# A change to a kernel

A Trainium2 kernel in raw Bass. Each change is traced through the code before it is run; then its result is given, and at the end why.

## The inputs

From the reference program:

~~~python
D_MODEL = 1024
BATCH = 1
SEQ = 256
DEPTH = 1
D_MIX = D_MODEL
ATTN_WIDTH = D_MIX // 2
HGRN_WIDTH = D_MIX - ATTN_WIDTH
ATTN_HEAD_DIM = 64
N_Q_HEADS = ATTN_WIDTH // ATTN_HEAD_DIM
N_KV_HEADS = 2
KV_WIDTH = N_KV_HEADS * ATTN_HEAD_DIM
WINDOW = 128
ATTN_BLOCK = 128
HGRN_HEAD_DIM = 128
N_HGRN_HEADS = HGRN_WIDTH // HGRN_HEAD_DIM
HGRN_CHUNK = 64
N_EXPERTS = 32
TOP_K = 4
D_EXPERT = D_MODEL
SWIGLU_LIMIT = 7.0
SWIGLU_ALPHA = 1.702
LN_EPS = 1e-5
RMS_EPS = 1e-6
DEEPNORM_ALPHA = (2.0 * DEPTH) ** 0.25
DEEPNORM_BETA = (8.0 * DEPTH) ** -0.25
IN_WIDTHS = (ATTN_WIDTH, KV_WIDTH, KV_WIDTH, HGRN_WIDTH, HGRN_WIDTH, HGRN_WIDTH, HGRN_WIDTH, HGRN_WIDTH)
IN_COLS = sum(IN_WIDTHS)
IN_SPLITS = tuple(int(c) for c in np.cumsum(IN_WIDTHS)[:-1])
kernel_name = 'hymba_swa_hgrn2_moe_encoder'
_drawn_inputs = setup_inputs
def setup_inputs(seed: int = 0) -> dict:
    key = jax.random.key(seed)
    ks = jax.random.split(key, 20)
    f32 = jnp.float32
    nrm = lambda k, shape, sc: jax.random.normal(k, shape, f32) * sc
    col_scale = jnp.concatenate([
        jnp.full((w,), sc, f32) for w, sc in zip(
            IN_WIDTHS, (1.0, 1.0, DEEPNORM_BETA, 1.0, DEEPNORM_BETA, 1.0, 1.0, 1.0))])
    return {
        'x': nrm(ks[0], (BATCH, SEQ, D_MODEL), 1.0),
        'emb_ln_g': 1.0 + nrm(ks[1], (D_MODEL,), 0.02),
        'emb_ln_b': nrm(ks[2], (D_MODEL,), 0.02),
        'w_in': nrm(ks[3], (DEPTH, D_MODEL, IN_COLS), D_MODEL ** -0.5) * col_scale,
        'attn_sink': nrm(ks[4], (DEPTH, N_Q_HEADS), 0.5),
        'hgrn_lb_logits': nrm(ks[5], (2, DEPTH + 1, HGRN_WIDTH), 0.1),
        'hgrn_norm_g': 1.0 + nrm(ks[6], (DEPTH, HGRN_WIDTH), 0.02),
        'w_out': nrm(ks[7], (DEPTH, D_MIX, D_MODEL), D_MIX ** -0.5 * DEEPNORM_BETA),
        'ln1_g': 1.0 + nrm(ks[8], (DEPTH, D_MODEL), 0.02),
        'ln1_b': nrm(ks[9], (DEPTH, D_MODEL), 0.02),
        'w_router': nrm(ks[10], (DEPTH, D_MODEL, N_EXPERTS), D_MODEL ** -0.5),
        'b_router': nrm(ks[11], (DEPTH, N_EXPERTS), 0.01),
        'w_up': nrm(ks[12], (DEPTH, N_EXPERTS, D_MODEL, 2 * D_EXPERT), D_MODEL ** -0.5),
        'b_up': nrm(ks[13], (DEPTH, N_EXPERTS, 2 * D_EXPERT), 0.01),
        'w_down': nrm(ks[14], (DEPTH, N_EXPERTS, D_EXPERT, D_MODEL), D_EXPERT ** -0.5 * DEEPNORM_BETA),
        'b_down': nrm(ks[15], (DEPTH, N_EXPERTS, D_MODEL), 0.01),
        'ln2_g': 1.0 + nrm(ks[16], (DEPTH, D_MODEL), 0.02),
        'ln2_b': nrm(ks[17], (DEPTH, D_MODEL), 0.02),
    }
def setup_inputs(seed=0):
    import zlib
    import numpy as np
    out = dict(_drawn_inputs(seed))
    spreads = {}
    factors = {'attn_sink': 4.59,
     'hgrn_norm_g': 4.64,
     'b_router': 2.935,
     'b_up': 8.0,
     'b_down': 8.0,
     'ln2_g': 2.864,
     'ln2_b': 2.874}
    for name, (base, spread) in spreads.items():
        noise = np.random.default_rng([zlib.crc32(name.encode()), seed]).standard_normal(out[name].shape)
        drawn = base * np.exp(spread * noise) if base else spread * noise
        out[name] = __import__('jax').numpy.asarray(drawn.astype(out[name].dtype))
    for name, factor in factors.items():
        out[name] = (out[name] * factor).astype(out[name].dtype)
    return out
~~~

## The kernel

This version passes the check below. Parts that the changes do not touch are left out, as marked.

~~~python
from contextlib import ExitStack
import concourse.bass as bass
from concourse import mybir
F32 = mybir.dt.float32
F32R = mybir.dt.float32r
BF16 = mybir.dt.bfloat16
I32 = mybir.dt.int32
U32 = mybir.dt.uint32
ALU = mybir.AluOpType
ACT = mybir.ActivationFunctionType
AX_X = mybir.AxisListType.X
P = 128
# ... lines 13 to 21 left out
def counted(eng, sem):
    state = {"n": 0}
    def tick(ins):
        state["n"] += 1
        ins.then_inc(sem, 1)
    def settle():
        eng.wait_ge(sem, state["n"])
    def link(ins):
        tick(ins)
        settle()
    return link, tick, settle, state
def encoder_layer(nc, x, emb_ln_g, emb_ln_b, w_in, attn_sink, hgrn_lb_logits, hgrn_norm_g, w_out,
                  ln1_g, ln1_b, w_router, b_router, w_up, b_up, w_down, b_down, ln2_g, ln2_b, out):
    D = x.shape[2]
    KT = D // P
    TT = x.shape[1] // P
# ... lines 38 to 59 left out
    with ExitStack() as ctx:
        def sb(name, shape, dt=F32):
            return ctx.enter_context(nc.sbuf_tensor(name, shape, dt))
        def sem(name):
            return ctx.enter_context(nc.semaphore(name))
        bank = [ctx.enter_context(nc.psum_tensor(f"bank{i}", [P, 512], F32)) for i in range(8)]
        with nc.sbuf_tensor("ring_r", [P, CHUNKS, CW], F32R) as ring_r, \
                nc.sbuf_tensor("wbuf_r", [P, WBUF // 2, 4096], F32R) as wbuf_r, \
                nc.sbuf_tensor("hT_r", [P, KT, TOK], F32R), \
                nc.sbuf_tensor("X_r", [P, TT, D], F32R), \
                nc.sbuf_tensor("tail_r", [P, 4 * NH * TOK + 2 * TT * D], F32R) as tail_r:
# ... lines 71 to 96 left out
        glu, lin, sig = (wbuf[:, 0, o:o + 512] for o in (1536, 3072, 3584))
        act_ = sig
        X = sb("X", [P, TT, D])
# ... lines 100 to 109 left out
        h_high, h_low = (tail_r[:, o:o + KT * TOK].rearrange("p (k n) -> p k n", k=KT) for o in (2 * NH * TOK, 4 * NH * TOK + 2 * D))
        def w_high(u):
            return halves_r[:, 6 + (u - SPLIT[0]) % 4, :]
        def w_low(u):
            return wbuf_r[:, u % WBUF // 2, u % 2 * 2048:(u % 2 + 1) * 2048]
        tail_mem = sb("tail_mem", [P, 4 * NH * TOK + 2 * TT * D])
        lncat = tail_mem[:, 4 * NH * TOK:]
        lnp = lncat[:, 0:2 * D].rearrange("p (i n) -> p i n", i=2)
        ln2p = wbuf[:, 1, 0:2 * D].rearrange("p (i n) -> p i n", i=2)
        kpad = lnp[:, 0, :].rearrange("p (g o n) -> p g o n", g=NG, o=2)
        attT = lncat[:, 2 * D:3 * D].rearrange("p (k n) -> p k n", n=TOK)
        rec = lncat[:, 3 * D:4 * D].rearrange("p (t n) -> p t n", t=TT)
        mixa = tail_mem[:, 0:4 * NH * TOK]
        qhT = mixa[:, 0:1024]
        ih = mixa[:, 3072:4096].rearrange("p (t n) -> p t n", t=TT)
        gz = mixa[:, 2048:3072].rearrange("p (t n) -> p t n", t=TT)
        qaT = mixa[:, 1024:2048].rearrange("p (j n) -> p j n", j=HQ // 2)
        BUFS = CHUNKS + 4
        FIXED = NE - 2
        FIRST_DOUBLE = 6
        va = sb("va", [P, TT, P])
        ident = sb("ident", [P, P])
        ident_a = sb("ident_a", [P, P])
        ones = sb("ones", [P, P])
        below = sb("below", [P, P])
        maskF = sb("maskF", [P, P])
        maskB = sb("maskB", [P, P])
        dist = sb("dist", [P, TT, TOK])
        iota_s = sb("iota_s", [P, 2, SLOTS])
        part = sb("part", [P, 1])
        epsc = sb("epsc", [P, 2])
        warm = sb("warm", [P, 1])
        normg = sb("normg", [P, HW])
        wr = sb("wr", [P, KT, NE])
        br = sb("br", [P, NE])
        sink = sb("sink", [P, HQ])
        rows = sb("rows", [32, P])
        ln1rows = sb("ln1rows", [2 * KT, P])
        embT = sb("embT", [P, 2, KT])
        lnT = sb("lnT", [P, 2, KT])
        gb = sb("gb", [P, 2, NE])
        gmean = sb("gmean", [P, NE])
        lbt = sb("lbt", [P, 2, 2, NH])
        lb = sb("lb", [P, 2, NH])
        oml = sb("oml", [P, 2, NH])
        lbs = sb("lbs", [P, 2, NH])
        lbe = sb("lbe", [P, 2, 2, NH])
        st = sb("st", [P, TT, 2, 6])
        mv = sb("mv", [P, TT, 2])
        rstd = sb("rstd", [P, TT])
        mx = sb("mx", [P, QPG])
        nm, den, es, rden = (sb(n, [P, 2, QPG]) for n in ("nm", "den", "es", "rden"))
        decay = sb("decay", [P, 2, NH * NC])
        ssq = sb("ssq", [P, TT, NH])
        rr = sb("rr", [P, TT, NH])
        lg = sb("lg", [P, TT, NE])
        m8 = sb("m8", [P, TT, 8])
# ... lines 167 to 172 stand in the diff
        gate = sb("gate", [P, TT, NE])
        key = sb("key", [P, TT, NE])
        cnt = sb("cnt", [NE, 8])
        esel = sb("esel", [P, NPASS])
        base = sb("base", [NE, NPASS])
        plan = sb("plan", [1, NPASS + 2], I32)
        xg = dist[:, :, :].rearrange("p t n -> p (t n)")
        wtmp = dist[:, 0, :].rearrange("p (k e) -> p k e", k=KT)
        bsel = sb("bsel", [P, SLOTS], BF16)
        trio = sb("trio", [P, NE])
        putT = sb("putT", [P, TOK])
# ... lines 184 to 190 stand in the diff
                 "y_normed stored dve_step act_step pool_step tail_step").split()
        s = {n: sem(n) for n in names}
        win_in = [sem(f"win_in{i}") for i in range(WBUF)]
        proj_read = [sem(f"proj_read{i}") for i in range(len(GROUPS))]
        job_read = [sem(f"job_read{i}") for i in range(4)]
        chunk_in = [sem(f"chunk_in{i}") for i in range(BUFS)]
        BATCH = [(t, g) for t in range(TT) for g in range(NG)]
        def two(kind, b):
            return [(kind, b, 0), (kind, b, 1)]
        def two_of(name):
            return [("proj", name, 0), ("proj", name, 1)]
        STEPS = [("hT", 0, 0), ("hT", 0, 1), ("first", 0, 0), ("hT", 1, 0), ("hT", 1, 1), ("first", 0, 1), ("first", 1, 0)]
        STEPS += [("first", 1, 1), ("proj", "qa", 1), ("proj", "kv", 0)] + two_of("zf0") + two("score", 0) + two("score", 1)
        STEPS += two_of("zf1") + two("pT", 0) + two("score", 2)
        STEPS += two_of("qh") + two("pT", 1) + two("score", 3)
        STEPS += [("proj", "ih", 0), ("pv", 0, 0), ("proj", "ih", 1)] + two("pT", 2) + two("kpT", 0)
        STEPS += [("proj", "zg", 0)] + two("kpT", 1) + two("aT", 0) + two("aT", 1) + [("lnT", 0, 0)] + two("pT", 3)
        STEPS += [("proj", "zg", 1), ("pv", 1, 0), ("kv", 0, 0), ("kv", 1, 0)]
        STEPS += [("kv", 0, 1), ("kv", 1, 1), ("mix", 1, (0, 0)), ("kv", 0, 2), ("kv", 1, 2), ("mix", 1, (0, 1)), ("gsum", 0, 0)]
        STEPS += [("o", 0, 0), ("mix", 0, (0, 0)), ("mix", 0, (0, 1)), ("catT", 2, 0), ("o", 1, 0)]
        STEPS += [("mix", 0, (1, 0)), ("catT", 3, 0), ("mix", 0, (1, 1)), ("mix", 1, (1, 0)), ("mix", 1, (1, 1))]
        STEPS += two("x1T", 0) + two("x1T", 1) + two("logit", 0) + two("logit", 1)
        jobs = [x for x in STEPS if x[0] not in ("first", "proj", "mix", "logit")]
        J = {j: n for n, j in enumerate(jobs)}
        def job_is_done(eng, j):
            eng.wait_ge(s["job_done"], J[j] + 1)
        def job_is_read(eng, j):
            eng.wait_ge(job_read[J[j] % 4], J[j] // 4 + 1)
        def job_bank(j):
            return bank[J[j] % 4]
        def read(ins, j):
            ins.then_inc(job_read[J[j] % 4], 1)
        rank_bank = (bank[1], bank[6])
        def proj_bank(name, i):
            return bank[4 + 2 * (GI[name] % 2) + i]
        def kpt(d):
            return hg[d]["Dl"].rearrange("p (t n) -> p t n", t=TT)
        def a_of(d):
            return hg[d]["A"][:, 0:TT * NH * HG_CHUNK].rearrange("p (t h n) -> p t h n", t=TT, h=NH)
        def unit_is_done(eng, name, half=1):
            eng.wait_ge(s["proj_done"], UI[name, half if (name, 1) in UI else 0] + 1)
        def tiles_of(ap, c):
            return ap.rearrange("p (h c n) -> p c h n", h=2, c=2)[:, c]
        def pair(name, c):
            return proj_bank(name, c)[:, :].rearrange("p (h n) -> p h n", h=2)
        def chunk_of(d, i):
            return i if d == 0 else NC - 1 - i
        w_in_v = w_in[0].rearrange("(k p) n -> p k n", p=P)
        w_out_v = w_out[0].rearrange("(k p) n -> p k n", p=P)
        up_v = w_up[0].rearrange("e (j p a) n -> e j p (a n)", p=P, a=4)
        dn_v = w_down[0].rearrange("e (p a) n -> e p (a n)", p=P)
        x_v = x[0].rearrange("(t p) n -> p t n", p=P)
        out_v = out[0].rearrange("(t p) n -> p t n", p=P)
        block = ctx.enter_context(nc.Block())
        ring8, wbuf8 = (m[:, :, :].rearrange("p c n -> p (c n)") for m in (ring, wbuf))
        def buffer(n, units=1):
# ... lines 247 to 293 left out
        def _(sp):
            for t in range(TT):
                sp.dma_start(X[:, t, :], x_v[:, t, :]).then_inc(s[f"x_in{t}"], 16)
# ... lines 297 to 337 left out
            sp.wait_ge(s["mix_done"], 2 * TT)
            load_chunk(sp, 7)
            sp.wait_ge(s["job_done"], J["catT", 3, 0] + 1)
            sp.wait_ge(s["x1_ready"], 2 * TT)
# ... lines 342 to 353 left out
            for i, v in enumerate((ln2_g, ln2_b)):
                sp.dma_start(ln2p[:, i, :], v[0].partition_broadcast(P)).then_inc(s["ln2_in"], 16)
# ... lines 356 to 368 left out
            for t in range(TT):
                for n in range(2):
                    w = slice(n * D // 2, (n + 1) * D // 2)
                    sp.wait_ge(s["y_normed"], 2 * t + n + 1)
                    sp.dma_start(out_v[:, t, w], X[:, t, w]).then_inc(s["stored"], 16)
            sp.wait_ge(s["stored"], 16 * 2 * TT)
        @block.gpsimd
        def _(pool):
# ... lines 377 to 379 left out
            const(g.memset(epsc[:, 0:1], LN_EPS))
            const(g.memset(epsc[:, 1:2], RMS_EPS))
# ... lines 382 to 414 left out
        def _(act):
            a = nc.scalar
            link, tick, settle, _ = counted(act, s["act_step"])
# ... lines 418 to 420 left out
            def ln_std(n, t):
                act.wait_ge(s["var_ready"], 2 * n + t + 1)
                a.activation(rstd[:, t:t + 1], mv[:, t, 1:2], ACT.Sqrt, bias=epsc[:, 0:1]).then_inc(s["std_ready"], 1)
            def preload(f):
                link(a.activation(warm[:, :], epsc[:, 0:1], f))
# ... lines 426 to 430 left out
            preload(ACT.Sqrt)
            ln_std(0, 0)
            act.wait_ge(s["hT_params"], 1)
            for t in range(TT):
                if t == 1:
                    ln_std(0, 1)
                job_is_done(act, ("hT", t, 0))
                for k in range(4):
                    ins = a.activation(hT[:, k, t * P:(t + 1) * P], job_bank(("hT", t, 0))[:, k * P:(k + 1) * P],
                                       ACT.Identity, bias=embT[:, 1, k:k + 1], scale=embT[:, 0, k:k + 1])
                    if k < 3:
                        tick(ins)
                    if k == 2:
                        settle()
                read(ins, ("hT", t, 0))
            def high(u):
# ... lines 447 to 449 left out
                a.copy(w_high(u), w_raw(u)).then_inc(s["w_high_ready"], 1)
            high(1)
            for i in range(2):
                for t in range(TT):
                    job_is_read(act, ("hT", t, i))
                a.copy(h_high[:, 4 * i:4 * i + 4, :], hT[:, 4 * i:4 * i + 4, :]).then_inc(s["h_high_ready"], 1)
# ... lines 456 to 462 left out
            for i, g in enumerate((ln1_g, ln1_b)):
                act.dma_start(ln1rows[i * KT:(i + 1) * KT, :], g[0].rearrange("(k p) -> k p", p=P)).then_inc(s["ln1rows_in"], 16)
            act.wait_ge(s["lbm_ready"], 1)
            a.activation(lbe[:, :, :, :], lbe[:, :, :, :], ACT.Exp).then_inc(s["lb_exp"], 1)
            def sig_gate(d):
                name = f"zf{d}"
                unit_is_done(act, name)
                tick(a.activation(tiles_of(hg[d]["k"], 0), pair(name, 0), ACT.Sigmoid))
# ... lines 471 to 474 left out
            def exps(d):
                act.wait_ge(s["exps_in"], 2 * d + 1)
                a.activation(hg[d]["qrel"], hg[d]["A"], ACT.Exp).then_inc(s["k_ready"], 1)
                a.activation(hg[d]["krel"], hg[d]["A"], ACT.Exp, scale=-1.0).then_inc(s["k_ready"], 1)
# ... lines 479 to 481 left out
            def probs(b):
                act.wait_ge(s["mx_ready"], b + 1)
                for j in range(QPG):
                    sc = score[b % 2][:, j * TOK:(j + 1) * TOK]
                    tick(a.activation(sc, sc, ACT.Exp, bias=nm[:, b % 2, j:j + 1], scale=DH ** -0.5,
                                      accum_out=den[:, b % 2, j:j + 1]))
                settle()
# ... lines 489 to 514 left out
            tick(a.copy(tiles_of(q4, 0), pair("qa", 0)))
# ... lines 516 to 542 left out
            preload(ACT.Sqrt)
            for t in range(TT):
                job_is_done(act, ("o", t, 0))
                for h in range(NH):
                    w = slice(h * P, (h + 1) * P)
                    ins = a.activation(scanm[:, t * HW + h * P:t * HW + (h + 1) * P], job_bank(("o", t, 0))[:, w], ACT.Square,
                                       accum_out=ssq[:, t, h:h + 1])
                    tick(ins)
                settle()
                a.activation(rr[:, t, :], ssq[:, t, :], ACT.Sqrt, bias=epsc[:, 1:2], scale=1.0 / P).then_inc(s["rms_std"], 1)
# ... lines 553 to 556 left out
            ln_std(1, 0)
            turned("x1T", 0, 0)
            turned("x1T", 0, 1)
            turned("x1T", 1, 0)
            turned("x1T", 1, 1)
            ln_std(1, 1)
            preload(ACT.Exp)
            act.wait_ge(s["top_ready"], 1)
            for t in range(TT):
                a.activation(g4[:, t, :], m8[:, t, 0:TOPK], ACT.Exp, bias=nm0[:, t:t + 1],
                             accum_out=gs[:, t:t + 1]).then_inc(s["g4_ready"], 1)
            def tokens_out(p):
                act.wait_ge(s["gath_done"], p + 1)
                a.copy(xg, bank[0][:, :]).then_inc(s["xg_ready"], 1)
            def tokens_in(p):
                act.wait_ge(s["xT_ps"], p + 1)
                a.copy(xT.rearrange("p (c i) s -> p i c s", c=2),
                       bank[1][:, :].rearrange("p (i c s) -> p i c s", i=4, c=2)).then_inc(s["xT_ready"], 1)
            def activated(p):
                for n in range(2):
                    act.wait_ge(s["glu_ready"], 2 * p + n + 1)
                    w = slice(n * 256, n * 256 + 256)
                    a.activation(sig[:, w], glu[:, w], ACT.Sigmoid, scale=SIG_ALPHA).then_inc(s["sig_ready"], 1)
            def summed(used, b=2):
                act.wait_ge(s["chunk_used"], used)
                a.copy(ysb, bank[b][:, :]).then_inc(s["y_ready"], 1)
            def act_turned(p):
                act.wait_ge(s["actT_ps"], p + 1)
                a.copy(actT, bank[3][:, :]).then_inc(s["actT_ready"], 1)
            def gates_turned(p, b=2):
                act.wait_ge(s["put_ps"], p + 2)
                a.copy(putT[:, :], bank[b][:, 0:TOK]).then_inc(s["put_ready"], 1)
            def expert_pass(p):
                activated(p)
                summed(p * CHUNKS + used(down_at(-1, DNC - 1)))
                tokens_out(p + 1)
                act_turned(p)
                tokens_in(p + 1)
                gates_turned(p)
            tokens_out(0)
            tokens_in(0)
            preload(ACT.Sigmoid)
            act.wait_ge(s["plan_ready"], 3)
            act.wait_ge(s["bias_in"], 32)
            act.sem_inc(s["put_ready"], 1)
            act.sem_inc(s["y_ready"], 1)
            last_pass = act.value_load(plan[0:1, NPASS + 1:NPASS + 2], min_val=NE - 1, max_val=NPASS - 2)
            activated(0)
            gates_turned(0)
            tokens_out(1)
            act_turned(0)
            tokens_in(1)
            with act.Fori(1, last_pass) as p:
                expert_pass(p)
            activated(last_pass)
            preload(ACT.Sqrt)
            summed(last_pass * CHUNKS + used(down_at(-1, DNC - 1)))
# ... lines 614 to 621 stand in the diff
            link, tick, settle, vstate = counted(dve, s["dve_step"])
            def norm_stats(src, t):
                for h in range(2):
                    tick(v.bn_stats(st[:, t, h, :], src[:, t, h * 512:(h + 1) * 512]))
                settle()
                v.bn_aggr(mv[:, t, :], st[:, t, :, :]).then_inc(s["var_ready"], 1)
            def turned(kind, t, i):
                job_is_done(dve, (kind, t, i))
                read(v.tensor_copy(hT[:, 4 * i:4 * i + 4, t * P:(t + 1) * P],
                                   job_bank((kind, t, i))[:, :].rearrange("p (k n) -> p k n", k=4)), (kind, t, i))
            def centred(t):
                dve.wait_ge(s["std_ready"], t + 1)
                link(v.reciprocal(rstd[:, t:t + 1], rstd[:, t:t + 1]))
                v.tensor_scalar(X[:, t, :], X[:, t, :], mv[:, t, 0:1], rstd[:, t:t + 1], ALU.subtract,
                                ALU.mult).then_inc(s["h_ready"], 1)
            def scaled_out(t):
                job_is_done(dve, ("hT", t, 1))
                for k in range(4):
                    ins = v.tensor_scalar(hT[:, 4 + k, t * P:(t + 1) * P], job_bank(("hT", t, 1))[:, k * P:(k + 1) * P],
                                          embT[:, 0, 4 + k:5 + k], embT[:, 1, 4 + k:5 + k], ALU.mult, ALU.add)
                    if k < 3:
                        tick(ins)
                    if k == 2:
                        settle()
                read(ins, ("hT", t, 1))
            dve.wait_ge(s["x_in0"], 16)
            norm_stats(X, 0)
            centred(0)
            dve.wait_ge(s["lb_ps"], 1)
            v.tensor_copy(embT[:, :, :], bank[7][:, 16:32].rearrange("p (m k) -> p m k", m=2)).then_inc(s["hT_params"], 1)
            dve.wait_ge(s["x_in1"], 16)
            norm_stats(X, 1)
            dve.wait_ge(s["hT_params"], 1)
            scaled_out(0)
            centred(1)
            tick(v.tensor_copy(lbt[:, :, :, :], bank[7][:, 0:16].rearrange("p (d i h) -> p d i h", d=2, i=2)))
            settle()
            scaled_out(1)
            def low(u):
                dve.wait_ge(s["w_high_ready"], u - SPLIT[0] + 1)
                v.tensor_tensor(w_low(u), w_raw(u), w_high(u).bitcast(F32), ALU.subtract).then_inc(s["w_low_ready"], 1)
            low(1)
            for i in range(2):
                dve.wait_ge(s["h_high_ready"], i + 1)
                for t in range(TT):
                    job_is_read(dve, ("hT", t, i))
                k4 = slice(4 * i, 4 * i + 4)
                v.tensor_tensor(h_low[:, k4, :], hT[:, k4, :], h_high[:, k4, :].bitcast(F32),
                                ALU.subtract).then_inc(s["h_low_ready"], 1)
            low(2)
            def embedded(t):
                link(v.tensor_tensor(X[:, t, :], X[:, t, :], lnp[:, 0, :], ALU.mult))
                link(v.tensor_tensor(X[:, t, :], X[:, t, :], lnp[:, 1, :], ALU.add))
            link(v.tensor_tensor(lbs[:, :, :], lbt[:, :, 0, :], lbt[:, :, 1, :], ALU.max))
            v.tensor_tensor(lbe[:, :, :, :], lbt[:, :, :, :],
                            lbs[:, :, :].unsqueeze(2).broadcast_to([P, 2, 2, NH]), ALU.subtract).then_inc(s["lbm_ready"], 1)
            dve.wait_ge(s["consts"], CONSTS)
            link(v.tensor_tensor(trio[:, :], ident[:, 0:NE], ident[:, NE:2 * NE], ALU.add))
            link(v.tensor_tensor(trio[:, :], trio[:, :], ident[:, 2 * NE:3 * NE], ALU.add))
# ... lines 681 to 687 left out
            link(v.tensor_tensor(lbs[:, :, :], lbe[:, :, 0, :], lbe[:, :, 1, :], ALU.add))
            link(v.reciprocal(lbs[:, :, :], lbs[:, :, :]))
            link(v.tensor_tensor(lb[:, :, :], lbe[:, :, 0, :], lbs[:, :, :], ALU.mult))
            link(v.tensor_scalar(oml[:, :, :], lb[:, :, :], -1.0, 1.0, ALU.mult, ALU.add))
# ... lines 692 to 694 left out
            for g in range(NG):
                for o in range(2):
                    tick(v.tensor_copy(kpad[o * DH:(o + 1) * DH, g, o, :], proj_bank("kv", 0)[g * DH:(g + 1) * DH, 0:TOK]))
            tick(v.tensor_copy(va[:, :, :], proj_bank("kv", 1)[:, 0:TOK].rearrange("p (t n) -> p t n", t=TT)))
            settle()
# ... lines 700 to 702 left out
            def bias_rest(r, n):
                dve.wait_ge(s["bup_split"], 2 * n - 1)
                v.tensor_tensor(braw[r, :], braw[r, :], bsplit16[r, :], ALU.subtract).then_inc(s["bias_left"], 1)
            def cseq(ap):
                return ap.rearrange("p (c n) -> p c n", n=HG_CHUNK)
            def gates(d):
                dve.wait_ge(proj_read[GI[f"zf{d}"]], 1)
                B = hg[d]
                for h in range(NH):
                    w = slice(h * TOK, (h + 1) * TOK)
                    tick(v.tensor_scalar(B["qe"][:, w], B["k"][:, w], oml[:, d, h:h + 1], lb[:, d, h:h + 1], ALU.mult, ALU.add))
                settle()
                v.tensor_scalar(B["k"], B["qe"], -1.0, 1.0, ALU.mult, ALU.add).then_inc(s["logf_ready"], 1)
            def rescaled(d):
# ... lines 717 to 719 left out
                link(v.tensor_tensor_scan(B["C"][:, way], scanm, B["C"][:, way], 0.0, ALU.mult, ALU.add))
# ... lines 721 to 723 left out
                v.tensor_tensor(cseq(B["A"]), C3, C3[:, :, ref:ref + 1].broadcast_to(shape),
                                ALU.subtract).then_inc(s["exps_in"], 1)
                v.tensor_tensor(cseq(B["Dl"]), C3[:, :, last:last + 1].broadcast_to(shape), C3,
                                ALU.subtract).then_inc(s["exps_in"], 1)
            def q_in():
                unit_is_done(dve, "qh")
                tick(v.tensor_copy(tiles_of(qhT, 0), pair("qh", 0)))
                tick(v.tensor_copy(tiles_of(qhT, 1), pair("qh", 1)))
                settle()
                dve.sem_inc(proj_read[GI["qh"]], 1)
            def scaled(d):
# ... lines 735 to 737 left out
                tick(v.tensor_copy(decay[:, d, :], cseq(B["qe"])[:, :, last]))
# ... lines 739 to 741 left out
                tick(v.memset(a_of(d), 0.0))
                settle()
                v.tensor_tensor(B["qe"], B["qe"], qhT, ALU.mult).then_inc(s["S_ready"], 1)
            def scores(b):
# ... lines 746 to 748 left out
                for h in range(2):
                    job_is_done(dve, ("score", b, h))
                    for q in range(2):
                        head = g * QPG + 2 * q + h
                        slope = 2.0 ** (-8.0 * (head + 1) / HQ)
                        ins = v.scalar_tensor_tensor(
                            out=score[b % 2][:, (2 * q + h) * TOK:(2 * q + h + 1) * TOK], in0=dist[:, t, :],
                            scalar=slope * DH ** 0.5, in1=job_bank(("score", b, h))[:, q * TOK:(q + 1) * TOK],
                            op0=ALU.mult, op1=ALU.add)
                        if q == 0:
                            tick(ins)
                    read(ins, ("score", b, h))
                settle()
# ... lines 762 to 766 left out
                link(v.tensor_tensor(es[:, b % 2, :], sink[:, g * QPG:(g + 1) * QPG], mx[:, :], ALU.subtract))
                v.tensor_scalar(nm[:, b % 2, :], mx[:, :], -1.0, None, ALU.mult).then_inc(s["mx_ready"], 1)
            def shared(b):
                dve.wait_ge(s["prob_ready"], b + 1)
                link(v.tensor_tensor(den[:, b % 2, :], den[:, b % 2, :], es[:, b % 2, :], ALU.add))
# ... lines 772 to 782 left out
            def states(d, i):
# ... lines 784 to 787 left out
                else:
                    job_is_read(dve, ("kv", d, i - 1))
                    for h in range(NH):
                        w = slice(h * P, (h + 1) * P)
                        ins = v.scalar_tensor_tensor(out=S(d, i)[:, w], in0=S(d, i - 1)[:, w],
                                                     scalar=decay[:, d, h * NC + c:h * NC + c + 1], in1=ps[:, w],
                                                     op0=ALU.mult, op1=ALU.add)
                        if h < NH - 1:
                            tick(ins)
# ... lines 797 to 813 left out
            tick(v.tensor_copy(ih[:, 0, :], proj_bank("ih", 0)[:, :]))
# ... lines 815 to 826 left out
            tick(v.tensor_reduce(gb[:, 1, :], wtmp.rearrange("p k e -> p e k"), AX_X, ALU.add))
            link(v.tensor_tensor(wr[:, :, :], wr[:, :, :], each(0), ALU.mult))
            link(v.tensor_reduce(gb[:, 0, :], wr[:, :, :].rearrange("p k e -> p e k"), AX_X, ALU.add))
            dve.sem_inc(s["gsum_in"], 1)
# ... lines 831 to 843 left out
            tick(v.tensor_tensor(br[:, :], gsum[:, NE:2 * NE], br[:, :], ALU.add))
            link(v.tensor_scalar(gmean[:, :], gsum[:, 0:NE], 1.0 / D, None, ALU.mult))
            dve.sem_inc(job_read[J["gsum", 0, 0] % 4], 1)
            v.tensor_tensor(wr[:, :, :], wr[:, :, :], gmean[:, :].unsqueeze(1).broadcast_to([P, KT, NE]),
                            ALU.subtract).then_inc(s["router_in"], 1)
            for t in range(TT):
                dve.wait_ge(s["rms_std"], t + 1)
                link(v.reciprocal(rr[:, t, :], rr[:, t, :]))
                for h in range(NH):
                    tick(v.scalar_tensor_tensor(
# ... lines 854 to 856 left out
                settle()
# ... lines 858 to 862 left out
            def summed(t, n):
                dve.wait_ge(s["mix_done"], 2 * t + n + 1)
                w = slice(n * 512, n * 512 + 512)
                v.scalar_tensor_tensor(out=X[:, t, w], in0=X[:, t, w], scalar=DEEP_ALPHA, in1=bank[4 + 2 * t + n][:, :],
                                       op0=ALU.mult, op1=ALU.add).then_inc(s["pre_ready"], 1)
                dve.wait_ge(s["pre_ready"], 2 * t + n + 1)
                tick(v.bn_stats(st[:, t, n, :], X[:, t, w]))
            def spread(t):
                settle()
                v.bn_aggr(mv[:, t, :], st[:, t, :, :]).then_inc(s["var_ready"], 1)
                dve.wait_ge(s["var_ready"], TT + t + 1)
            aside = wbuf[:, 0, 3072:4096]
            def centred_on(t, n):
# ... lines 876 to 878 left out
                tick(v.scalar_tensor_tensor(out=aside[:, w] if t == 0 else X[:, t, w], in0=X[:, t, w], scalar=mv[:, t, 0:1],
                                            in1=lnp[:, 0, w], op0=ALU.subtract, op1=ALU.mult))
            def inverted(t):
                dve.wait_ge(s["std_ready"], TT + t + 1)
                link(v.reciprocal(rstd[:, t:t + 1], rstd[:, t:t + 1]))
            def normed(t, n):
# ... lines 885 to 887 left out
                v.scalar_tensor_tensor(out=X[:, t, w], in0=aside[:, w] if t == 0 else X[:, t, w], scalar=rstd[:, t:t + 1],
                                       in1=lnp[:, 1, w], op0=ALU.mult, op1=ALU.add).then_inc(s["x1_ready"], 1)
            def logits(t):
                dve.wait_ge(s["logit_done"], t + 1)
                link(v.scalar_tensor_tensor(out=lg[:, t, :], in0=bank[4 + t][:, 0:NE], scalar=rstd[:, t:t + 1], in1=br[:, :],
                                            op0=ALU.mult, op1=ALU.add))
# ... lines 894 to 898 left out
                v.tensor_reduce(mask[:, t, :], hot[:, 0, t, :, :].rearrange("p j e -> p e j"), AX_X,
                                ALU.add).then_inc(s["mask_ready"], 1)
            def keys(t):
                dve.wait_ge(s["rank_done"], t + 1)
                dve.wait_ge(s["mask_ready"], t + 1)
                link(v.scalar_tensor_tensor(out=key[:, t, :], in0=rank_bank[t][:, 0:NE],
                                            scalar=NOT_HERE, in1=mask[:, t, :], op0=ALU.add, op1=ALU.mult))
                v.tensor_scalar(key[:, t, :], key[:, t, :], -NOT_HERE, None, ALU.add).then_inc(s["key_ready"], 1)
# ... lines 907 to 916 left out
            settle()
# ... lines 918 to 928 left out
            settle()
# ... lines 930 to 933 left out
            for t in range(TT):
                tick(v.tensor_scalar(nm0[:, t:t + 1], m8[:, t, 0:1], -1.0, None, ALU.mult))
            settle()
            dve.sem_inc(s["top_ready"], 1)
            four = [P, TT, TOPK, NE]
            dve.wait_ge(s["g4_ready"], TT)
            link(v.reciprocal(gs[:, :], gs[:, :]))
            link(v.tensor_tensor(g4[:, :, :], g4[:, :, :], gs[:, :].unsqueeze(2).broadcast_to([P, TT, TOPK]), ALU.mult))
            for t in range(TT):
                tick(v.tensor_tensor(hot[:, 1, t, :, :], hot[:, 0, t, :, :],
                                     g4[:, t, :].unsqueeze(2).broadcast_to([P, TOPK, NE]), ALU.mult))
            settle()
            v.tensor_reduce(gate[:, :, :], hot[:, 1, :, :, :].rearrange("p t j e -> p t e j"), AX_X,
                            ALU.add).then_inc(s["gate_ready"], 1)
            link(v.tensor_copy(cnt[:, 0:1], bank[7][0:NE, 0:1]))
            for i in range(1, TOK // SLOTS):
                tick(v.tensor_scalar(cnt[:, i:i + 1], cnt[:, 0:1], float(SLOTS * i + 1), None, ALU.is_ge))
            settle()
            v.tensor_reduce(cnt[:, 4:5], cnt[:, 1:4], AX_X, ALU.add).then_inc(s["ex_ready"], 1)
            dve.wait_ge(s["route_done"], 1)
            tick(v.tensor_copy(keyT, bank[5][0:NE, 0:TOK]))
            for c in range(2):
                tick(v.tensor_copy(putT[c * SLOTS:c * SLOTS + NE, :], bank[5][0:NE, TOK:2 * TOK]))
            link(v.tensor_scalar(cnt[:, 5:6], bank[7][0:NE, 1:2], float(NE), None, ALU.add))
            link(v.tensor_scalar(dlt[:, 0, :], iota_s[0:NE, 0, 0:NPASS], cnt[:, 5:6], None, ALU.subtract))
            link(v.tensor_scalar(dlt[:, 1, :], dlt[:, 0, :], 0.0, None, ALU.is_ge))
            link(v.scalar_tensor_tensor(out=dlt[:, 2, :], in0=dlt[:, 0, :], scalar=cnt[:, 4:5], in1=dlt[:, 1, :],
                                        op0=ALU.is_lt, op1=ALU.mult))
            link(v.tensor_scalar(dlt[:, 0, :], dlt[:, 0, :], 1.0, -float(SLOTS), ALU.add, ALU.mult))
            tick(v.tensor_tensor(base[:, :], dlt[:, 0, :], dlt[:, 2, :], ALU.mult))
            for i in range(3):
                tick(v.tensor_copy(esel[i * NE:(i + 1) * NE, NE:NPASS], dlt[:, 2, NE:NPASS]))
            tick(v.tensor_copy(esel[:, 0:NE], trio[:, :]))
            settle()
            dve.sem_inc(s["sel_ready"], 1)
            tick(v.tensor_scalar(ident_a[:, :], ident[:, :], DEEP_ALPHA, None, ALU.mult))
            dve.wait_ge(s["plan_ps"], 1)
            v.tensor_copy(plan[0:1, 0:NPASS], bank[4][0:1, 0:NPASS]).then_inc(s["plan_ready"], 1)
            v.tensor_scalar(plan[0:1, NPASS:NPASS + 1], bank[4][0:1, NPASS:NPASS + 1], float(NE), None,
                            ALU.add).then_inc(s["plan_ready"], 1)
            v.tensor_scalar(plan[0:1, NPASS + 1:NPASS + 2], bank[4][0:1, NPASS:NPASS + 1], float(NE - 1), None,
                            ALU.add).then_inc(s["plan_ready"], 1)
            tick(v.tensor_copy(keyp[:, :, :], bank[6][:, 128:128 + TT * NPASS].rearrange("p (t n) -> p t n", t=TT)))
            tick(v.tensor_copy(gatep[:, :, :], bank[6][:, 256:256 + TT * NPASS].rearrange("p (t n) -> p t n", t=TT)))
            settle()
            dve.sem_inc(s["plan_read"], 1)
            done = vstate["n"]
            def expert_pass(p, here, following, first=False, last=False):
                dve.wait_ge(s["put_ps"], p + 1)
                for t in range(TT):
                    v.tensor_scalar(gpick[:, t, :], iota_s[:, :, :].rearrange("p a n -> p (a n)"),
                                    keyp[:, t, here], gatep[:, t, here],
                                    ALU.is_equal, ALU.mult).then_inc(s["picked"], 1)
                dve.wait_ge(s["gath_done"], p + 1)
                dve.wait_ge(s["chunk_used"], used(up_at(0, 0)) if first else p * CHUNKS + used(up_at(1, 0)) - CHUNKS)
                for t in range(0 if last else TT):
                    v.tensor_scalar(pick[:, t, :], iota_s[:, 0, :], keyp[:, t, following], None,
                                    ALU.is_equal).then_inc(s["picked"], 1)
                if not last:
                    v.tensor_copy(bsel[:, :], esel[:, following].broadcast_to([P, SLOTS])).then_inc(s["picked"], 1)
                for n in range(2):
                    dve.wait_ge(s["chunk_used"], used(up_at(0, UPC - 1)) if first else p * CHUNKS + used(up_at(1, UPC - 1)) - CHUNKS)
                    pair = bank[n][:, :].rearrange("p (f two) -> p f two", two=2)
                    w = slice(n * 256, n * 256 + 256)
                    v.tensor_scalar(glu[:, w], pair[:, :, 0], LIMIT, None, ALU.min).then_inc(s["glu_ready"], 1)
                    v.tensor_scalar(lin[:, w], pair[:, :, 1], LIMIT, -LIMIT, ALU.min, ALU.max).then_inc(s["lin_ready"], 1)
                for n in range(2):
                    w = slice(n * 256, n * 256 + 256)
                    dve.wait_ge(s["lin_ready"], 2 * p + n + 1)
                    dve.wait_ge(s["glu_ready"], 2 * p + n + 1)
                    v.scalar_tensor_tensor(out=lin[:, w], in0=lin[:, w], scalar=1.0, in1=glu[:, w],
                                           op0=ALU.add, op1=ALU.mult).then_inc(s["dve_step"], 1)
                    dve.wait_ge(s["dve_step"], done + 2 * p + n + 1)
                    dve.wait_ge(s["sig_ready"], 2 * p + n + 1)
                    v.tensor_tensor(act_[:, w], lin[:, w], sig[:, w], ALU.mult).then_inc(s["act_ready"], 1)
            dve.wait_ge(s["plan_ready"], 3)
            expert_pass(0, slice(0, 1), slice(1, 2), first=True)
            last_pass = dve.value_load(plan[0:1, NPASS + 1:NPASS + 2], min_val=NE - 1, max_val=NPASS - 2)
            with dve.Fori(1, last_pass) as p:
                expert_pass(p, bass.ds(p, 1), bass.ds(p + 1, 1))
# ... lines 1014 to 1031 stand in the diff
                for n in range(2):
                    w = slice(n * 512, n * 512 + 512)
                    v.scalar_tensor_tensor(out=X[:, t, w], in0=X[:, t, w], scalar=rstd[:, t:t + 1],
                                           in1=ln2p[:, 1, w], op0=ALU.mult, op1=ALU.add).then_inc(s["y_normed"], 1)
        @block.tensor
        def _(pe):
            mm = nc.tensor.matmul
            tr = nc.tensor.transpose
            pe.wait_ge(s["consts"], IDENT_CONSTS)
            def turn(b, src, tiles):
                for n, (t, k) in enumerate(tiles):
                    ins = tr(b[:, n * P:(n + 1) * P], src[:, t, k * P:(k + 1) * P], ident[:, :])
                return ins
            def keep_warm(b, n):
                for _ in range(n):
                    mm(b[:, 0:P], ident[:, :], ident[:, :], start=True, stop=True)
            WARM = {("hT", 0, 0): (9, 3)}
            def project(name, half):
                u, g = UI[name, half], GI[name]
                if half == 0 and g == 1:
                    pe.wait_ge(s["lbm_ready"], 1)
                if half == 0 and g >= 2:
                    pe.wait_ge(proj_read[g - 2], 1)
                w = w_raw(u).rearrange("p (k n) -> p k n", k=KT)
                pe.wait_ge(win_in[u % WBUF], 16 * (u // WBUF + 1))
                def products(outs, columns=True):
                    for k in range(KT):
                        for out, wc, hc in outs:
                            ops = (w[:, k, wc], hT[:, k, hc])
                            ins = mm(out, *(ops if columns else ops[::-1]), start=(k == 0), stop=(k == KT - 1))
                    return ins
                def rounded(outs, columns=True):
                    high, low = (x.rearrange("p (k n) -> p k n", k=KT) for x in (w_high(u), w_low(u)))
                    for i, (wp, hp) in enumerate(((high, h_high), (low, h_high), (high, h_low))):
                        if i == 0:
                            pe.wait_ge(s["w_high_ready"], u - SPLIT[0] + 1)
                            pe.wait_ge(s["h_high_ready"], 2)
                        elif i == 1:
                            pe.wait_ge(s["w_low_ready"], u - SPLIT[0] + 1)
                        else:
                            pe.wait_ge(s["h_low_ready"], 2)
                        for k in range(KT):
                            for out, wc, hc in outs:
                                ops = (wp[:, k, wc], hp[:, k, hc])
                                ins = mm(out, *(ops if columns else ops[::-1]), start=(i == 0 and k == 0),
                                         stop=(i == 2 and k == KT - 1))
                    return ins
                if u in SPLIT:
                    products = rounded
                tiles = [slice(i * P, (i + 1) * P) for i in range(2)]
                side_by = slice(half * 256, half * 256 + 256)
                if name in ("zf0", "zf1", "qh", "qa"):
                    ins = products([(proj_bank(name, c)[:, side_by], tiles[c], slice(0, TOK)) for c in range(2)])
                elif name == "kv":
                    products([(proj_bank(name, 0)[:, 0:TOK], tiles[0], slice(0, TOK))])
                    for t in range(TT):
# ... lines 1088 to 1103 left out
            def mix_out(t, part_, n):
# ... lines 1105 to 1113 left out
                for k in range(4 * part_, 4 * part_ + 4):
                    ins = mm(bank[4 + 2 * t + n][:, :], (attT if part_ == 0 else hT)[:, k, t * P:(t + 1) * P],
                             wbuf[:, 1 + k // 4, (k % 4) * D + n * 512:(k % 4) * D + (n + 1) * 512],
                             start=(k == 0), stop=(k == KT - 1))
                if part_ == 1:
                    ins.then_inc(s["mix_done"], 1)
# ... lines 1120 to 1162 left out
            for step in STEPS:
# ... lines 1164 to 1173 left out
                if kind == "logit":
                    pe.wait_ge(s["router_in"], 1)
# ... lines 1176 to 1179 left out
                    if i == 1:
                        ins.then_inc(s["logit_done"], 1)
# ... lines 1182 to 1194 left out
                if kind == "hT":
                    pe.wait_ge(s["h_ready"], d + 1)
                    ins = turn(b, X, [(d, 4 * i + k) for k in range(4)])
                elif kind == "x1T":
                    pe.wait_ge(s["pre_ready"], 2 * d + i + 1)
                    ins = turn(b, X, [(d, 4 * i + k) for k in range(4)])
# ... lines 1201 to 1241 left out
                elif kind == "lnT":
                    pe.wait_ge(s["ln1rows_in"], 32)
                    ins = tr(b[:, 0:2 * KT], ln1rows[:, :], ident[0:2 * KT, 0:2 * KT])
                elif kind == "gsum":
                    pe.wait_ge(s["gsum_in"], 1)
# ... lines 1247 to 1254 left out
            for t in range(TT):
                keep_warm(bank[0], (7, 9)[t])
                pe.wait_ge(s["mask_ready"], t + 1)
# ... lines 1258 to 1262 left out
            def places():
                pe.wait_ge(s["gate_ready"], 1)
# ... lines 1265 to 1279 left out
            def gather(first=False):
                for t in range(TT):
                    if first:
                        pe.wait_ge(s["picked"], t + 1)
                    for c in range(2):
                        if first:
                            pe.wait_ge(s["x1_ready"], (2, 2, 3, 4)[2 * t + c])
                        ins = mm(bank[0][c * SLOTS:(c + 1) * SLOTS, :], pick[:, t, :], X[:, t, c * 512:(c + 1) * 512],
                                 start=(t == 0), stop=(t == TT - 1))
                ins.then_inc(s["gath_done"], 1)
            def gather_turned(p):
                pe.wait_ge(s["xg_ready"], p + 1)
                for i in range(4):
                    ins = tr(bank[1][:, i * P:(i + 1) * P], xg[:, i::4], ident[:, :])
                ins.then_inc(s["xT_ps"], 1)
            def scatter(start=False, last=False):
                for q in range(4):
                    r = slice((q % 2) * SLOTS, (q % 2 + 1) * SLOTS)
                    ins = mm(bank[4 + q][:, :], putT[r, (q // 2) * P:(q // 2 + 1) * P], ysb[r, :], start=start, stop=last)
                    if last:
                        ins.then_inc(s["scat_done"], 1)
            def residual():
                for q in range(4):
                    mm(bank[4 + q][:, :], ident_a[:, :], X[:, q // 2, (q % 2) * 512:(q % 2 + 1) * 512], start=False, stop=False)
# ... lines 1304 to 1371 left out
            def down(p, last=False, turning=None):
# ... lines 1373 to 1375 left out
                for i in range(DNC):
# ... lines 1377 to 1379 left out
                    for a in range(4):
# ... lines 1381 to 1386 left out
                        for c in range(2):
                            ins = mm(bank[1 if last else 2][c * SLOTS:(c + 1) * SLOTS, :], actT[:, at:at + SLOTS],
                                     wk[:, a * D + c * 512:a * D + (c + 1) * 512],
# ... lines 1390 to 1452 left out
~~~

## The check

Each version is built for the chip and then run in the instruction-level simulator with its race detector on. The run must end, and the outputs must be finite and agree with the reference within bounds. A version can fail by a data race, a semaphore race, a deadlock, NaN or inf, wrong values, a read of memory that it has not written, or a refusal by the build. The simulator fills memory that was never written with NaN and refuses most reads of bytes that still belong to an earlier tile.

## Change 1, to the kernel above

~~~diff
--- before.py
+++ after.py
@@ -167,6 +167,9 @@
         i8 = sb("i8", [P, TT, 8], U32)
         i8f = sb("i8f", [P, TT, 8])
         nm0 = sb("nm0", [P, TT])
+        tot = sb("tot", [P, 2, 2])
+        tot2 = sb("tot2", [P, 2])
+        negm = sb("negm", [P, 1])
         g4 = sb("g4", [P, TT, TOPK])
         gs = sb("gs", [P, TT])
         mask = sb("mask", [P, TT, NE])
@@ -184,7 +187,7 @@
         names = ("x_in0 x_in1 emb_in rows_in ln1_in ln2_in par_in "
                  "wout_in bias_in braw_in bias_left bup_split bup_in zeroed consts h_ready lb_ps proj_done job_done logf_ready logf_in exps_in "
                  "k_ready var_ready std_ready zg_sig mx_ready prob_ready prob_shared rec_cat rms_std mix_half "
-                 "mix_done hT_params h_high_ready h_low_ready w_high_ready w_low_ready ln1rows_in gsum_in router_in pre_ready x1_ready logit_done top_ready g4_ready mask_ready gate_ready "
+                 "mean_ready mix_done hT_params h_high_ready h_low_ready w_high_ready w_low_ready ln1rows_in gsum_in router_in pre_ready x1_ready logit_done top_ready g4_ready mask_ready gate_ready "
                  "rank_done ex_ready route_done key_ready sel_ready plan_ps plan_ready lbm_ready lb_exp "
                  "kpT_ready aT_ready S_ready chunk_used picked put_ps gath_done xg_ready xT_ps actT_ps "
                  "half_in last_in scat_done plan_read put_ready xT_ready actT_ready y_ready glu_ready lin_ready sig_ready act_ready "
@@ -614,8 +617,18 @@
             act_turned(last_pass)
             gates_turned(last_pass, b=0)
             summed(last_pass * CHUNKS + used(down_at(-1, DNC - 1)) + DNC, b=1)
-            for t in range(TT):
-                ln_std(2, t)
+            def totalled(f, m, **how):
+                for n in range(2):
+                    act.wait_ge(s["scat_done"], 3 + n)
+                    tick(a.activation((xg, glu)[n], bank[6 + n][:, :], f, accum_out=tot[:, m, n:n + 1], **how))
+                settle()
+                link(a.activation(tot2[:, m:m + 1], tot[:, m, 0:1], ACT.Identity, bias=tot[:, m, 1:2]))
+            totalled(ACT.Identity, 0)
+            a.activation(negm[:, :], tot2[:, 0:1], ACT.Identity, scale=-1.0 / D).then_inc(s["mean_ready"], 1)
+            ln_std(2, 0)
+            act.wait_ge(s["mean_ready"], 1)
+            totalled(ACT.Square, 1, bias=negm[:, 0:1])
+            a.activation(rstd[:, 1:2], tot2[:, 1:2], ACT.Sqrt, bias=epsc[:, 0:1], scale=1.0 / D).then_inc(s["std_ready"], 1)
         @block.vector
         def _(dve):
             v = nc.vector
@@ -1014,18 +1027,22 @@
             expert_pass(last_pass, bass.ds(last_pass, 1), None, last=True)
             _, t3, s3, _ = counted(dve, s["tail_step"])
             dve.wait_ge(s["ln2_in"], 32)
+            for n in range(2):
+                dve.wait_ge(s["scat_done"], n + 1)
+                t3(v.bn_stats(st[:, 0, n, :], bank[4 + n][:, :]))
+            s3()
+            v.bn_aggr(mv[:, 0, :], st[:, 0, :, :]).then_inc(s["var_ready"], 1)
             for t in range(TT):
-                for n in range(2):
-                    dve.wait_ge(s["scat_done"], 2 * t + n + 1)
-                    t3(v.bn_stats(st[:, t, n, :], bank[4 + 2 * t + n][:, :]))
-                s3()
-                v.bn_aggr(mv[:, t, :], st[:, t, :, :]).then_inc(s["var_ready"], 1)
-            for t in range(TT):
-                dve.wait_ge(s["var_ready"], 2 * TT + t + 1)
+                if t == 0:
+                    dve.wait_ge(s["var_ready"], 2 * TT + 1)
+                else:
+                    dve.wait_ge(s["std_ready"], 2 * TT + 2)
+                    dve.wait_ge(s["scat_done"], 2 * TT)
                 for n in range(2):
                     w = slice(n * 512, n * 512 + 512)
-                    t3(v.scalar_tensor_tensor(out=X[:, t, w], in0=bank[4 + 2 * t + n][:, :], scalar=mv[:, t, 0:1],
-                                              in1=ln2p[:, 0, w], op0=ALU.subtract, op1=ALU.mult))
+                    t3(v.scalar_tensor_tensor(out=X[:, t, w], in0=bank[4 + 2 * t + n][:, :],
+                                              scalar=negm[:, 0:1] if t else mv[:, t, 0:1], in1=ln2p[:, 0, w],
+                                              op0=ALU.add if t else ALU.subtract, op1=ALU.mult))
                 dve.wait_ge(s["std_ready"], 2 * TT + t + 1)
                 t3(v.reciprocal(rstd[:, t:t + 1], rstd[:, t:t + 1]))
                 s3()
~~~

### Trace

1. The diff, hunk by hunk.
- Buffers: adds `tot` [P,2,2], `tot2` [P,2] and `negm` [P,1], all F32 in SBUF.
- Names: adds one semaphore, `mean_ready`.
- Scalar engine tail: `ln_std(2, 0)` and `ln_std(2, 1)` become `totalled`, a mean, `ln_std(2, 0)`, a sum of squares and a direct write of `rstd[:, 1:2]`. It reads banks 6 and 7 and writes `xg` and `glu` as throwaway outputs. It waits on `scat_done` 3 and 4 and on `mean_ready` 1.
- Vector tail: `bn_stats` stays for t=0 only (banks 4 and 5). For t=1, `var_ready` is replaced by `std_ready` and `scat_done` waits, and the subtraction of `mv` by an addition of `negm`.

2. Space and names. The three buffers need 16, 8 and 4 bytes per partition, which is small even with padding. The full total cannot be formed from the printed lines. One more semaphore joins a list of under a hundred names plus the small arrays, against the 256 on the core in the Trainium skill's overview, of which some are reserved. `mean_ready` occurs nowhere else in the printed code, so nothing else increments it.

3. `var_ready` by hand. `norm_stats(X, 0)` and `norm_stats(X, 1)` give 2; `spread` waits `TT + t + 1`, so it raises the count to 3 and 4. The tail's single `bn_aggr` gives 5. `ln_std(2, 0)` waits `2 * 2 + 0 + 1` = 5, and the vector engine waits `2 * TT + 1` = 5. The value 6 is no longer reached. Does anything printed still wait for it? `ln_std(2, 1)` did and is removed, and so is the vector wait for t=1. This closes.

4. `std_ready` by hand. `ln_std(0,0)`, `(0,1)`, `(1,0)` and `(1,1)` give 4, `ln_std(2, 0)` gives 5 and the last activation gives 6. The vector engine waits `2 * TT + t + 1` = 5 for t=0 and `2 * TT + 2` = 6 for t=1. Could the wait for 5 be met by the last activation's increment? That instruction comes after `ln_std(2, 0)` on a queue the Trainium skill calls strict FIFO, with `settle()` waits between them. The increments come in the intended order.

5. `scat_done` and the banks. `scatter(last=True)` writes `bank[4 + q]` for q=0..3 and increments each time, so 3 means bank 6 is final and 4 means bank 7 is. `act.wait_ge(s["scat_done"], 3 + n)` precedes the read of `bank[6 + n]`. While the scalar engine reads bank 6, PE may write bank 7 and the vector engine may read banks 4 and 5: different banks, which the PSUM page allows.

6. Can the vector engine's t=1 read of banks 6 and 7 collide with the scalar engine's second sweep? Both sweeps are ticked on `act_step`, and `settle()` waits for them before the `link`, which itself settles. Only then does the final Sqrt carry `then_inc(s["std_ready"], 1)`. The vector engine waits for 6 before reading bank 6. The `bn_stats` on those two banks are gone. The two readers are fully ordered.

7. The throwaway output `xg`. It is `dist` flattened, 2 x 256 = 512 fp32, matching a 512-wide bank. Its last PE reader is `gather_turned(last_pass)`, which increments `xT_ps` to `last_pass + 1`. The scalar engine waited for that in `tokens_in(p + 1)` on the loop's last trip, p = `last_pass - 1`. Moreover PE matmuls complete in program order, so `scat_done` 3 also covers it. The vector engine's reads of `dist` in `scores` and `wtmp` lie far earlier.

8. The throwaway output `glu` is `wbuf[:, 0, 1536:2048]`, 512 wide. Its last vector readers are the `scalar_tensor_tensor` operations with `in1=glu[:, w]`. Each is waited on through `dve_step` before the multiply that increments `act_ready`. The printed lines omit PE's wait on `act_ready`, but its result feeds the `actT_ps` awaited in `act_turned(last_pass)`, ahead of the new write. The scalar engine's own Sigmoid reads of `glu` are behind `sig_ready` in that same chain. `ln2p` is `wbuf[:, 1, 0:2 * D]`, so the new write does not touch the final gains. If a late weight load used this range, its PE reader would precede `scat_done` 3. `totalled` is called twice and overwrites both outputs; the first call's `settle()` orders those writes.

9. Dependencies inside the scalar engine. `tot[:, m, 0:1]` and `tot[:, m, 1:2]` are settled before the Identity that adds them. `tot2[:, 0:1]` is linked before `negm` reads it. `negm` is guarded by `act.wait_ge(s["mean_ready"], 1)` before Square takes it as a bias. `tot2[:, 1:2]` is linked before the final Sqrt. Does the vector engine get `negm` in order? The scalar engine observed `mean_ready` before the instruction that raises `std_ready` to 6, so that wait carries it too.

10. Does `accum_out` need `tot` to be zeroed? `den[:, b % 2, ...]` is reused by passes b and b+2 without a printed clear, and after pass b it holds the sum increased by `es`. Lines around there are omitted, but `ssq` is also filled this way with no printed memset. `tot` is used in the same form, one output column per instruction, and each column is written only once. No unwritten cell is read on that pattern.

11. Does the `act_step` counter survive the dynamic loop? The printed `expert_pass` on the scalar engine has no `tick` or `link`; every instruction increments a named semaphore. `preload(ACT.Sqrt)` after the loop is linked once. The static count therefore matches the semaphore.

12. The arithmetic. `tot2[:, 0]` is the sum over 512 + 512 = 1024 values, D = 1024, and `negm` = -mean. Square evaluates `(x + negm)^2`, accumulated over both banks; Sqrt with scale `1.0 / D` and bias `epsc[:, 0:1]` gives sqrt(var + LN_EPS), the same population form as `bn_aggr`. The vector engine then uses `op0=ALU.add` with `negm` for t=1 and subtract with `mv` for t=0. The reciprocal and the final multiply-add are unchanged. Sqrt's error is the one `ln_std` already had, and centring before squaring avoids cancellation.

13. Earlier writes to `X`. Previously all four `scat_done` values came before any write; now `X[:, 0, ...]` is overwritten once 2 is reached. `residual()` reads all of X with `stop=False`, so it precedes the whole final scatter that has `stop=last`. By the in-order completion of PE, q=1's increment follows every residual matmul. `out_v` DMAs read each half only after its `y_normed`. No late reader of X remains.

14. Deadlock. The scalar engine finishes `summed(..., b=1)`, the producer of the final `y_ready`, before waiting on `scat_done`. The vector engine's t=0 `bn_aggr` needs only `scat_done` 2 and `ln2_in`, so `ln_std(2, 0)` is released. The vector engine's t=0 part needs `std_ready` 5, and t=1 needs 6, which depends on no vector work after that `bn_aggr`. There is no cycle.

15. Operand legality. The activations read one PSUM tensor and write fp32 SBUF, with [P,1] biases as in `ln_std`. The vector operations have one tensor input in PSUM, one in SBUF, and a [P,1] scalar. Nothing is refused by the stated rules.

16. Weighing. No step leaves a fault standing. The riskiest new access is the scalar engine's write over `glu`, closed by the wait in `act_turned(last_pass)` together with `act.wait_ge(s["scat_done"], 3 + n)`. Next comes the shared reading of banks 6 and 7, closed by `dve.wait_ge(s["std_ready"], 2 * TT + 2)`. What remains is unprinted `wbuf` layout and the small growth in SBUF. The forecast is that the version passes.

Verdict before the run: it passes the check (chance of passing: 90 in 100).

### Result

The version passed the check. It also gave the right result on a Trainium2 chip.

## Why change 1 passed

A near version failed with a data race:

~~~text
PsumBankConflict: PSUM bank conflict (core 0): DVE READ(bank6) and the earlier Activation READ(bank6) both use PSUM bank 6, partitions 0-31, and nothing orders them: the earlier instruction is Activation instruction #339 and engine DVE is only synchronized with Activation instructions through #338.
Prior Instruction I-800 : ACT Activation wait:S[scat_done]>=3 out=[dt.float32@dist_set:[[512, 128], [1, 512]], dt.float32@tot_set+2:[[4, 128], [1, 1]]] in=[dt.float32@bank6_set:[[512, 128], [1, 512]], dt.float32@negm_set:[[1, 128], [1, 1]], 1, 0] func=ActivationFunctionType.Square  update:S[act_step]++1
[cut]
~~~

From that version to this one:

~~~diff
--- before.py
+++ after.py
@@ -1037,5 +1037,5 @@
                     dve.wait_ge(s["var_ready"], 2 * TT + 1)
                 else:
-                    dve.wait_ge(s["mean_ready"], 1)
+                    dve.wait_ge(s["std_ready"], 2 * TT + 2)
                     dve.wait_ge(s["scat_done"], 2 * TT)
                 for n in range(2):
~~~

The place most likely to break was PSUM bank 6 (and bank 7). The scalar engine now reads each twice, once with `ACT.Identity` and once with `ACT.Square`, and the vector engine also reads them in its t=1 `scalar_tensor_tensor`. The Trainium skill's PSUM page decides the case: two engines must not access one bank and quadrant together, reads against reads included. The message applies the same rule.

The line that keeps it right is `dve.wait_ge(s["std_ready"], 2 * TT + 2)`. Four earlier `ln_std` calls give 4, `ln_std(2, 0)` gives 5, and the final Sqrt into `rstd[:, 1:2]` gives 6. That Sqrt issues only after the second `totalled` has settled both Square reads and linked their sum. Those two banks therefore have no scalar reader left when the vector engine starts.

The near version waited on `mean_ready` 1 there. The scalar instruction that writes `negm` raises it before the Square sweep, so it orders `negm` but not that sweep. The message names this pair: I-800, scalar instruction #339, a Square read of bank 6, against a vector read of bank 6, with the vector engine synchronized only through #338. `scat_done` orders PE's writes before readers, not two readers against each other.

The trace in hindsight. Step 6 decided it: the final Sqrt's `std_ready` follows both settled sweeps, and the vector engine waits for 6. Steps 3 and 4 recount correctly, at 5 for `var_ready` and 5 then 6 for `std_ready`. Step 8 rested on the unprinted wait for `act_ready` and on a guess about late weight loads. Step 10 inferred from `den` and `ssq` that `accum_out` needs no clearing. Step 13 assumed where `residual()` is called. Step 2 could not total SBUF. The simulator pass settles these doubts for the simulator, and the right result on the chip agrees with it.

To carry over. When a second engine starts reading a PSUM bank more than once and the other reader of that bank and quadrant comes after it, check that the other reader waits on a semaphore raised once the last of those reads has completed. A semaphore raised when an intermediate value such as the mean is ready does not cover the later sweep.
